# A change to a kernel

A Trainium2 kernel in Tile. Each change is traced through the code before it is run; then its result is given, and at the end why.

## The inputs

From the reference program:

~~~python
D_MODEL = 1024
BATCH = 1
SEQ = 512
DEPTH = 1
D_BRANCH = 512
N_BRANCHES = 3
EPS = 1e-6
GMLP_CHUNK = 128
GMLP_GROUPS = 4
GMLP_GDIM = D_BRANCH // GMLP_GROUPS
GLA_HEADS = 4
GLA_DK = D_BRANCH // 2 // GLA_HEADS
GLA_DV = D_BRANCH // GLA_HEADS
GLA_GATE_RANK = 16
GLA_GATE_TAU = 16.0
GLA_CHUNK = 64
DSA_HEADS = 4
DSA_HDIM = D_BRANCH // DSA_HEADS
DSA_IDX_HEADS = 4
DSA_IDX_DIM = 64
DSA_QBLOCK = 128
DSA_TOPK_MAX = 256
N_BUCKETS = 32
MAX_DISTANCE = 128
N_GROUPS = 4
EXPERTS_PER_GROUP = 4
N_EXPERTS = N_GROUPS * EXPERTS_PER_GROUP
D_EXPERT = 256
TOPK_IN_GROUP = 2
IN_SIZES = (
    D_BRANCH, D_BRANCH,
    GLA_HEADS * GLA_DK, GLA_HEADS * GLA_DK,
    GLA_HEADS * GLA_DV, GLA_HEADS * GLA_DV,
    GLA_GATE_RANK,
    DSA_HEADS * DSA_HDIM, DSA_HEADS * DSA_HDIM, DSA_HEADS * DSA_HDIM,
    DSA_IDX_HEADS * DSA_IDX_DIM, DSA_IDX_DIM, DSA_IDX_HEADS,
    N_BRANCHES * D_MODEL,
)
N_IN = sum(IN_SIZES)
N_META = 16
BLOCK_Q = 128
META_PAD = BLOCK_Q - N_META
def setup_inputs(seed=0):
    out = dict(first_inputs(seed))
    for name, value in second_inputs(seed + 1).items():
        if name != "x":
            out[name + "_2"] = value
    return out
def setup_inputs(seed=0):
    import zlib
    import numpy as np
    out = dict(_drawn_inputs(seed))
    spreads = {}
    factors = {'gmlp_ln_g': 4.503,
     'gmlp_ln_b': 22.964,
     'gmlp_b_s': 2.959,
     'gla_b_gate': 6.052,
     'gla_norm_g': 3.163,
     'dsa_qnorm_g': 8.0,
     'dsa_knorm_g': 8.0,
     'b_branch_gate': 4.775,
     'b_group': 51.369,
     'b_router': 44.499,
     'b_forget_2': 4.888,
     'g_ffn2_post_2': 3.684,
     'rel_bias': 4.629}
    for name, (base, spread) in spreads.items():
        noise = np.random.default_rng([zlib.crc32(name.encode()), seed]).standard_normal(out[name].shape)
        drawn = base * np.exp(spread * noise) if base else spread * noise
        out[name] = __import__('jax').numpy.asarray(drawn.astype(out[name].dtype))
    for name, factor in factors.items():
        out[name] = (out[name] * factor).astype(out[name].dtype)
    return out
~~~

## The kernel

This version passes the check below. Parts that the changes do not touch are left out, as marked.

~~~python
import math
from contextlib import ExitStack
import numpy as np
import concourse.bass as bass
import concourse.tile as tile
from concourse import mybir
from concourse._compat import with_exitstack
import concourse._compat as _compat
def _quiet(msg, *args, **kwargs):
    pass
_compat.warn_once_per_call_stack = _quiet
try:
    _compat.log.warn_once_per_call_stack = _quiet
    bass.log.warn_once_per_call_stack = _quiet
except Exception:
    pass
F32 = mybir.dt.float32
F32R = mybir.dt.float32r
I32 = mybir.dt.int32
AF = mybir.ActivationFunctionType
OP = mybir.AluOpType
AX = mybir.AxisListType
S = 512
D = 1024
KT = 8
EPS = 1e-6
NMETA = 16
L2 = S + NMETA
FF = 2816
FT = FF // 128
VEC = {}
def _vec_layout():
    pos = 0
    for name, n in (
        ("c", 8), ("b_mod", 48), ("g_norm1", 8), ("g_norm2", 8), ("gla_norm_g", 1),
        ("dsa_qnorm_g", 1), ("dsa_knorm_g", 1), ("b_branch_gate", 24),
        ("g_ffn1_pre_2", 8), ("g_ffn1_post_2", 8), ("g_mix_pre_2", 8), ("g_mix_post_2", 8),
        ("g_ffn2_pre_2", 8), ("g_ffn2_post_2", 8), ("conv_w_2", 12),
    ):
        VEC[name] = (pos, n)
        pos += n
    return pos
NVEC = _vec_layout()
def _fm(w):
    k, n = w.shape
    return w.reshape(k // 128, 128, n // 128, 128).transpose(2, 1, 0, 3).reshape(n // 128, 128, k)
def _tm(w):
    k = w.shape[0]
    return w.reshape(k // 256, 2, 128, 512).transpose(0, 2, 1, 3).reshape(k // 256, 128, 1024)
def _t5_buckets(n):
    d = np.arange(n)
    large = 16 + (np.log(np.maximum(d, 16).astype(np.float32) / np.float32(16))
                  / np.float32(math.log(8.0)) * np.float32(16)).astype(np.int32)
    return np.where(d < 16, d, np.minimum(large, 31))
# ... lines 55 to 109 left out
        w = f[f"w_ffn{i}_in_2"][0].reshape(8, 128, 2, FT, 128)
        o[f"wf{i}"] = np.ascontiguousarray(w.transpose(3, 2, 1, 0, 4).reshape(2 * FT, 128, 1024))
        w = f[f"w_ffn{i}_out_2"][0]
        o[f"wo{i}"] = np.ascontiguousarray(
            w.reshape(FT, 128, 8, 128).transpose(2, 1, 0, 3).reshape(8, 128, FF))
    q, k, v, fg, cb, cc, ci, ga, gc = np.split(
        f["w_in_2"][0], np.cumsum([512, 512, 512, 8, 512, 512, 512, 1024]).tolist(), axis=1)
    fp = np.zeros((D, 128), np.float32)
    fp[:, :8] = fg
    parts = [_fm(fp), _fm(q), _fm(k), _tm(v)]
    cc, ci, cb = _fm(cc), _fm(ci), _fm(cb)
    for j in range(4):
        parts += [cc[j:j + 1], ci[j:j + 1], cb[j:j + 1]]
    for b, g in ((f["w_conv_branch_2"][0], gc), (f["w_attn_branch_2"][0], ga)):
        b = b.reshape(4, 128, 4, 2, 128).transpose(2, 1, 3, 0, 4).reshape(4, 128, 1024)
        g = _fm(g)
        for j in range(4):
            parts.append(b[j:j + 1])
            parts.append(g[2 * j:2 * j + 2])
    parts.append(_fm(f["w_out_2"][0]))
    o["wb"] = np.concatenate(parts, 0)
    o["meta"] = np.ascontiguousarray(f["meta_tokens_2"].T.reshape(8, 128, NMETA).transpose(1, 0, 2))
    o["b_forget"] = f["b_forget_2"].reshape(8, 1)
    o["cm"], o["lv"] = _consts()
    return o
def _consts():
    cm = np.zeros((128, 4, 128), np.float32)
    p = np.arange(128)
    cm[p, 0, p] = 1.0
    cm[p, 1, 127 - p] = 1.0
    cm[:, 2, :] = (p[None, :] >= p[:, None])
    cm[:, 3, :] = np.where(p[None, :] <= p[:, None], 0.0, -1e30)
    lv = np.zeros((128, 8, 128), np.float32)
    for i in range(7):
        h = 64 >> i
        s, t = p[:, None] // h, p[None, :] // h
        lv[:, i, :] = ((s % 2 == 0) & (t == s + 1))
    lv[p, 7, p] = 1
    return cm, lv
AHEAD = 250
BEHIND = 600
FETCH = 600
SPLIT = 100
NEG = -3.0e38
TAKEN = -3.4e38
@with_exitstack
def kernel_body(ctx: ExitStack, tc: tile.TileContext, A, out, dbg=None):
    nc = tc.nc
    ve, sc, te, gp, sy = nc.vector, nc.scalar, nc.tensor, nc.gpsimd, nc.sync
    cst = ctx.enter_context(tc.tile_pool(name="cst", bufs=1))
    wst = ctx.enter_context(tc.tile_pool(name="wst", bufs=3))
    psp = ctx.enter_context(tc.tile_pool(name="psp", bufs=4, space=bass.MemoryType.PSUM))
    drp = ctx.enter_context(tc.tile_pool(name="drp", bufs=1, space=bass.MemoryType.DRAM))
    def acc():
        return psp.tile([128, 512], F32, tag="acc", name="acc")
    def aux():
        return psp.tile([128, 512], F32, tag="aux", name="aux", bufs=3)
    def dump(name, ap):
        if dbg is not None and name in dbg:
            sy.dma_start(dbg[name], ap)
    vec = cst.tile([128, NVEC + 5], F32, name="vec")
    sy.dma_start(vec, A["vec"])
    def V(name, i=0, n=1):
        p = VEC[name][0]
        return vec[:, p + i:p + i + n]
    cm = cst.tile([128, 4, 128], F32, name="cm")
    sy.dma_start(cm, A["cm"])
    ident, anti, upper, caus = (cm[:, i, :] for i in range(4))
    io4 = vec[:, NVEC:NVEC + 4]
    slot = vec[:, NVEC + 4:NVEC + 5]
    ones_d = cst.tile([128, 1], F32, name="ones_d")
    ve.memset(ones_d, 1.0 / D)
    ones_h = cst.tile([128, 1], F32, name="ones_h")
    ve.memset(ones_h, 1.0 / 128)
    ones_1 = cst.tile([128, 128], F32, name="ones_1")
    ve.memset(ones_1, 1.0)
    background = []
    def wload(src, n=1024):
        for _ in range(2):
            if background:
                background.pop(0)()
        with tc.high_priority(offset=AHEAD):
            raw = wst.tile([128, 1024], F32, tag="raw", name="raw", bufs=4)
            sy.dma_start(raw[:, :n], src)
            hi = wst.tile([128, 1024], F32R, tag="whi", name="whi")
            sc.activation(hi[:, :n], raw[:, :n], AF.Copy)
            lo = wst.tile([128, 1024], F32R, tag="wlo", name="wlo")
            ve.tensor_tensor(lo[:, :n], raw[:, :n], hi[:, :n].bitcast(F32), OP.subtract)
        return hi, lo
    def split(hi, lo, src):
        sc.activation(hi, src, AF.Copy)
        ve.tensor_tensor(lo, src, hi.bitcast(F32), OP.subtract)
    def mm3(ps, wh, wl, xh, xl, first, last):
        te.matmul(ps, wh, xh, start=first, stop=False)
        te.matmul(ps, wh, xl, start=False, stop=False)
        te.matmul(ps, wl, xh, start=False, stop=last)
    def lin_fm(src, xh, xl, k0=0, kt=KT):
        wh, wl = wload(src)
        ps = acc()
        for k in range(kt):
            c = slice((k0 + k) * 128, (k0 + k + 1) * 128)
            mm3(ps, wh[:, c], wl[:, c], xh[:, k, :], xl[:, k, :], k == 0, k == kt - 1)
        return ps
    def lin_tm(srcs, xh, xl):
        pss = [acc() for _ in range(4)]
        n = 2 * len(srcs)
        for i, src in enumerate(srcs):
            wh, wl = wload(src)
            for j in range(2):
                k = 2 * i + j
                c = slice(j * 512, (j + 1) * 512)
                for t in range(4):
                    r = slice(t * 128, (t + 1) * 128)
                    te.matmul(pss[t], xh[:, k, r], wh[:, c], start=k == 0, stop=False)
                    te.matmul(pss[t], xl[:, k, r], wh[:, c], start=False, stop=False)
                    te.matmul(pss[t], xh[:, k, r], wl[:, c], start=False, stop=k == n - 1)
        return pss
    wa = A["wa"]
    wpos = [0]
    def wnext(n=1, arr=None):
        arr = wa if arr is None else arr
        p = wpos[0]
        wpos[0] += n
        return arr[p] if n == 1 else [arr[p + i] for i in range(n)]
    res = ctx.enter_context(tc.tile_pool(name="res", bufs=1))
    wk = ctx.enter_context(tc.tile_pool(name="wk", bufs=4))
    b1x = ExitStack()
    b1 = b1x.enter_context(tc.tile_pool(name="b1", bufs=1))
    def rtile(name):
        return res.tile([128, KT, L2], F32, name=name, tag="x")[:, :, NMETA:]
    def w(n=512):
        return wk.tile([128, L2], F32, tag="w", name="w")[:, :n]
    def wd(n=512):
        return wk.tile([128, L2], F32, tag="wd", name="wd", bufs=4)[:, :n]
    def small(n, tag, bufs=2):
        return wk.tile([128, n], F32, tag=tag, name=tag, bufs=bufs)
    def s8(name, dt=F32):
        return b1.tile([128, 4, 512], dt, tag="s8", name=name, bufs=10)
    cact = cst.tile([128, 8], F32, name="cact")
# ... lines 249 to 251 left out
    mod = cst.tile([128, 48], F32, name="mod")
    def modulation(macc, i):
        for k in range(8):
            raw = wst.tile([128, 1024], F32, tag="raw", name="raw", bufs=4)
            sy.dma_start(raw, A["wmod"][i, k])
            if k == 0:
                ve.tensor_scalar(macc, raw, cact[:, k:k + 1], None, OP.mult)
            else:
                ve.scalar_tensor_tensor(macc, raw, cact[:, k:k + 1], macc, OP.mult, OP.add)
        ps = aux()
        for j in range(8):
            te.matmul(ps[:, j:j + 1], macc[:, j * 128:(j + 1) * 128], ones_1[:, 0:1], start=True, stop=True)
        ve.tensor_tensor(mod[:, i * 8:(i + 1) * 8], ps[:, :8], V("b_mod", i * 8, 8), OP.add)
    xt = rtile("xt")
    sy.dma_start(xt, A["xT"])
    def rsqrt_cols(dst, st, n, eps=EPS):
        x = small(16, "rq_x")[:, :n]
        t = small(16, "rq_t")[:, :n]
        ve.tensor_scalar(x, st, eps, None, OP.add)
        ve.tensor_scalar(t.bitcast(I32), x.bitcast(I32), 1, None, OP.logical_shift_right)
        ve.tensor_scalar(dst.bitcast(I32), t.bitcast(I32), -1.0, float(0x5F3759DF), OP.mult, OP.add)
        for _ in range(3):
            ve.tensor_tensor(t, dst, dst, OP.mult)
            ve.scalar_tensor_tensor(t, t, -0.5, x, OP.mult, OP.mult)
            ve.scalar_tensor_tensor(dst, t, 1.5, dst, OP.add, OP.mult)
    def sq_sum(st, src, col, first, last, w=w):
        sq = w()
        sc.activation(sq, src, AF.Square)
        for t in range(4):
            te.matmul(st[:, t:t + 1], sq[:, t * 128:(t + 1) * 128], col, start=first and t == 0,
                      stop=last and t == 3)
    def spread(cols, w=w):
        dg = w()
        for t in range(4):
            ve.tensor_scalar(dg[:, t * 128:(t + 1) * 128], ident, cols[:, t:t + 1], None, OP.mult)
        ps = aux()
        te.matmul(ps, ones_1, dg, start=True, stop=True)
        return ps
    def stat():
        return psp.tile([128, 16], F32, tag="st", name="st", bufs=1)
    hh = b1.tile([128, KT, S], F32R, name="hh", tag="hh")
    hl = b1.tile([128, KT, S], F32R, name="hl", tag="hl")
    def mod_norm(xt, hh, hl, g, sh, scl, each=None):
# ... lines 295 to 300 left out
        av = cst.tile([128, 8], F32, name="av" + g)
# ... lines 302 to 309 left out
    for i in (1, 0):
        modulation(b1.tile([128, 1024], F32, tag="t4a", name="macc"), i)
# ... lines 312 to 319 left out
    iw = b1.tile([128, 4, 4], F32, name="iw")
    pw = aux()
    for t in range(4):
        te.matmul(pw[:, t * 4:t * 4 + 4], misc[96:100, t * 128:(t + 1) * 128], ident[96:100, 96:100],
                  start=True, stop=True)
    ve.tensor_copy(iw, pw[:, :16].rearrange("p (a b) -> p a b", a=4))
    gw2 = wd(256)
# ... lines 327 to 329 left out
    lgate = b1.tile([128, 4, 256], F32, tag="t4b", name="lgate")
    for t in range(4):
        pz = aux()
        te.matmul(pz[:, :256], misc[64:80, t * 128:(t + 1) * 128], gw2[64:80, :], start=True, stop=True)
        ve.tensor_tensor(lgate[:, t, :], pz[:, :256], gbg, OP.add)
    rb = cst.tile([32, 4], F32, name="rb")
# ... lines 336 to 338 left out
    pl = aux()
    te.matmul(pl[0:4, :384], rb, bkt[0:32, 0:384], start=True, stop=True)
    line = w()
    ve.tensor_copy(line[0:4, 0:384], pl[0:4, :384])
    linedr = drp.tile([4, 384], F32, name="linedr")
    sy.dma_start(linedr, line[0:4, 0:384])
    dtp = b1.tile([128, 4, 256], F32, tag="t4a", name="dtp")
    for h in range(4):
# ... lines 347 to 349 left out
        pd = aux()
        te.matmul(pd[:, :256], anti, hank[:, 0:256], start=True, stop=True)
        ve.tensor_copy(dtp[:, h, :], pd[:, :256])
    masks = [caus]
    for i in range(1, 4):
        n = (i + 1) * 128
        score = b1.tile([128, 512], F32, tag="mk", name="score", bufs=3)
        for h in range(4):
            b = 64 * (h % 2)
            pr = aux()
            te.matmul(pr[:, :n], iq[b:b + 64, h // 2, i * 128:n], ik[b:b + 64, :n], start=True, stop=True)
            r = wd()
            sc.activation(r[:, :n], pr[:, :n], AF.Relu)
            if h == 0:
                ve.tensor_scalar(score[:, :n], r[:, :n], iw[:, i, h:h + 1], None, OP.mult)
            else:
                ve.scalar_tensor_tensor(score[:, :n], r[:, :n], iw[:, i, h:h + 1], score[:, :n],
                                        OP.mult, OP.add)
        gp.affine_select(out=score[:, i * 128:n], in_=score[:, i * 128:n], compare_op=OP.is_ge,
                         fill=NEG, base=0, pattern=[[-1, 128]], channel_multiplier=1)
        m8 = small(8, "m8")
        with tc.high_priority(offset=-BEHIND):
            for _ in range(16):
                ve.max(out=m8, in_=score[:, :n])
# ... lines 374 to 395 left out
    for i in range(4):
        n = (i + 1) * 128
        py = psp.tile([128, 512], F32, tag="st", name="py", bufs=1)
        for h in range(4):
            pl = aux()
            te.matmul(pl[:, :n], q8[:, h, i * 128:n], k8[:, h, :n], start=True, stop=True)
            lg = wd()
            ve.scalar_tensor_tensor(lg[:, :n], pl[:, :n], 128 ** -0.5, masks[i][:, :n], OP.mult, OP.add)
            a = max(n - 256, 0)
            ve.tensor_tensor(lg[:, a:n], lg[:, a:n], dtp[:, h, 256 - (n - a):], OP.add)
            mx = small(1, "mx")
            ve.tensor_reduce(mx, lg[:, :n], AX.X, OP.max, negate=True)
            sm = small(1, "sm")
            sc.activation(lg[:, :n], lg[:, :n], AF.Exp, bias=mx, accum_out=sm)
# ... lines 410 to 421 left out
    def bg_piece(i, n, k):
        raw, macc = bg[:, k % 3, :], bg[:, 3, :]
        sy.dma_start(raw, A["wmod"][i, k][:, n * 512:(n + 1) * 512])
        if k == 0:
            ve.tensor_scalar(macc, raw, cact[:, k:k + 1], None, OP.mult)
        else:
            ve.scalar_tensor_tensor(macc, raw, cact[:, k:k + 1], macc, OP.mult, OP.add)
        if k == 7:
            ps = aux()
            for j in range(4):
                te.matmul(ps[:, j:j + 1], macc[:, j * 128:(j + 1) * 128], ones_1[:, 0:1], start=True, stop=True)
            m = i * 8 + n * 4
            ve.tensor_tensor(mod[:, m:m + 4], ps[:, :4], V("b_mod", m, 4), OP.add)
    for i in (2, 4, 3, 5):
        for n in range(2):
            for k in range(8):
                background.append(lambda i=i, n=n, k=k: bg_piece(i, n, k))
    def gelu2(dst, ps):
        t = w()
        sc.activation(t, ps, AF.Square)
        ve.tensor_scalar(t, t, 0.044715, 1.0, OP.mult, OP.add)
        ve.tensor_tensor(t, t, ps, OP.mult)
        sc.activation(t, t, AF.Tanh, scale=math.sqrt(2.0 / math.pi))
        ve.scalar_tensor_tensor(dst, t, 1.0, ps, OP.add, OP.mult)
# ... lines 446 to 454 left out
    rc = small(16, "rc")
    rsqrt_cols(rc[:, 0:4], mv.rearrange("p (t two) -> p t two", two=2)[:, :, 1], 4, 4 * EPS)
    gl = s8("gl")
    sy.dma_start(gl[:, 0, :], A["gmlp_ln"][0:1, :].to_broadcast([128, 512]))
# ... lines 459 to 469 left out
    for g in range(4):
        ps = aux()
        for c in range(4):
            te.matmul(ps[:, c * 128:(c + 1) * 128], uv[:, 4 + c, g * 128:(g + 1) * 128],
                      gl[:, 3, g * 128:(g + 1) * 128], start=True, stop=True)
        y = w()
        ve.tensor_tensor(y.rearrange("p (c t) -> p c t", c=4), ps.rearrange("p (c t) -> p c t", c=4),
# ... lines 477 to 479 left out
    lv = cst.tile([128, 8, 128], mybir.dt.uint8, name="lv")
    lvf = wst.tile([128, 1024], F32, tag="raw", name="lvf", bufs=4)
# ... lines 482 to 484 left out
    for i in range(4):
        ps = lin_fm(wnext(), hh, hl)
        sc.activation(gqk[:, i, :], ps, AF.Copy, scale=0.125 if i < 2 else 1.0)
    sr = s8("sr")
    for i in range(4):
# ... lines 490 to 496 left out
    bbh = cst.tile([128, 24], F32, name="bbh")
    ve.tensor_scalar(bbh, V("b_branch_gate", 0, 24), 0.5, None, OP.mult)
    merged = rtile("merged")
    def branch(n, yh, yl, fin=None):
        for j in range(4):
            bh, bl = wload(wnext())
            for i in range(2):
# ... lines 504 to 506 left out
                sc.activation(th, pg, AF.Tanh, bias=bbh[:, n * 8 + m:n * 8 + m + 1], scale=0.5)
                pu = acc()
                for k in range(4):
                    c = slice((i * 4 + k) * 128, (i * 4 + k + 1) * 128)
                    mm3(pu, bh[:, c], bl[:, c], yh[:, k, :], yl[:, k, :], k == 0, k == 3)
                if n == 0:
                    ve.scalar_tensor_tensor(merged[:, m, :], th, 1.0, pu, OP.add, OP.mult)
                else:
                    ve.scalar_tensor_tensor(th, th, 1.0, pu, OP.add, OP.mult)
                    ve.tensor_tensor(merged[:, m, :], merged[:, m, :], th, OP.add)
# ... lines 517 to 527 left out
    for ti in range(2):
        ps = aux()
        for c in range(4):
            te.matmul(ps[:, c * 128:(c + 1) * 128], lgate[:, c, ti * 128:(ti + 1) * 128], upper,
                      start=True, stop=True)
        sc.activation(bcum[:, ti, :], ps, AF.Copy)
    T16 = 1.0 / 16
    kt = b1.tile([128, 4, 256], F32, tag="t4b", name="kt")
    eb = b1.tile([128, 2, 4], F32, name="eb")
    am = s8("am")
    gp.memset(am, 0.0)
    for ti in range(2):
# ... lines 540 to 555 left out
        for lev in range(8):
            if lev < 7:
                h = 64 >> lev
                z = wd()
                z4, b4, q4, k4 = (t.rearrange("p (n two h) -> p n two h", two=2, h=h) for t in (z, b, q, k))
                mid = b4[:, :, 0, h - 1:h].to_broadcast([128, 256 // h, h])
                ve.tensor_tensor(z4[:, :, 0, :], mid, b4[:, :, 0, :], OP.subtract)
# ... lines 563 to 566 left out
                zk = zq = z
            else:
                zk, zq = k, q
            for hd in range(2):
                r = slice(64 * hd, 64 * hd + 64)
                ps = aux()
                for c in range(4):
                    cc = slice(c * 128, (c + 1) * 128)
                    te.matmul(ps[:, cc], zk[r, cc], zq[r, cc], start=True, stop=True)
                ve.copy_predicated(am[:, 2 * ti + hd, :].rearrange("p (c t) -> p c t", c=4),
                                   lv[:, lev, None, :].to_broadcast([128, 4, 128]),
                                   ps.rearrange("p (c t) -> p c t", c=4))
    states = [None]
    for c in range(3):
        ps = aux()
        for hd in range(4):
            te.matmul(ps[64 * (hd % 2):64 * (hd % 2) + 64, (hd // 2) * 128:(hd // 2 + 1) * 128],
                      kt[:, c, hd * 64:(hd + 1) * 64], gv[:, c, hd * 128:(hd + 1) * 128],
                      start=True, stop=True)
        sn = b1.tile([128, 2, 128], F32, name="state", tag="state", bufs=3)
        if c == 0:
            ve.tensor_copy(sn, ps[:, :256].rearrange("p (a d) -> p a d", a=2))
        else:
            for ti in range(2):
                ve.scalar_tensor_tensor(sn[:, ti, :], states[c][:, ti, :], eb[:, ti, c:c + 1],
# ... lines 592 to 594 left out
    gng = cst.tile([128, 1], F32, name="gng")
    ve.tensor_scalar(gng, V("gla_norm_g"), 0.5, None, OP.mult)
    for hd in range(4):
        ps = aux()
        r = slice(64 * (hd % 2), 64 * (hd % 2) + 64)
        for c in range(4):
            cc = slice(c * 128, (c + 1) * 128)
            te.matmul(ps[:, cc], gv[:, c, hd * 128:(hd + 1) * 128], am[:, hd, cc], start=True, stop=c == 0)
            if c:
                te.matmul(ps[:, cc], states[c][r, hd // 2, :], qh[r, hd // 2, cc], start=False, stop=True)
        st = stat()
        sq_sum(st, ps, ones_h, True, True, wd)
        o = wd()
        ve.scalar_tensor_tensor(o, ps, gng, sr[:, hd, :], OP.mult, OP.mult)
# ... lines 609 to 622 left out
    SLOTS = 640 + 256
    disp = drp.tile([SLOTS, 1028], F32, name="disp")
    outr = drp.tile([SLOTS, 1024], F32, name="outr")
    mox = ExitStack()
    mo = mox.enter_context(tc.tile_pool(name="mo", bufs=1))
    def big(name, dt=F32R):
        return mo.tile([128, 4, 1024], dt, tag="big", name=name, bufs=4)
    def hrow():
        return mo.tile([128, 1028], F32, tag="ht", name="ht", bufs=2)
    def mt(name, *shape):
        return mo.tile([128, *shape], F32, name=name)
# ... lines 634 to 637 left out
    hres = res.tile([128, KT, L2], F32, name="hres", tag="x")
# ... lines 639 to 646 left out
    before = mt("before", 128)
    ve.tensor_tensor(before, upper, ident, OP.subtract)
    a2 = cst.tile([128, 8], F32, name="a2")
# ... lines 650 to 655 left out
    hall = mo.tile([128, 4, 1028], F32, name="hall")
    prt = psp.tile([128, 96], F32, tag="st", name="prt", bufs=1)
    tot = w()
    for m in range(KT):
# ... lines 660 to 663 left out
        if m == 0:
            sc.activation(tot, xm, AF.Square)
        else:
            sc.activation(sq, xm, AF.Square)
            if m < KT - 1:
                ve.tensor_tensor(tot, tot, sq, OP.add)
        for t in range(4):
            te.matmul(prt[:, t * 20:t * 20 + 20], xm[:, t * 128:(t + 1) * 128], wra[:, m, :],
                      start=m == 0 and t == 0, stop=False)
        for s_, f in ((tot, m == KT - 2), (sq, m == KT - 1)):
            for t in range(4 if f else 0):
                te.matmul(prt[:, 80 + t:81 + t], s_[:, t * 128:(t + 1) * 128], ones_d, start=False,
                          stop=m == KT - 1 and t == 3)
        pt = aux()
        for t in range(4):
# ... lines 679 to 711 left out
        return m
    goh = mt("goh", 4, 4)
    gm = first_of(lg[:, :, 0:4], goh, "g", 4)
    pp = aux()
    gflat = goh.rearrange("p t g -> p (t g)")
    te.matmul(pp[:, 0:16], ones_1, gflat, start=True, stop=True)
    te.matmul(pp[:, 16:32], before, gflat, start=True, stop=True)
    cp = mt("cp", 8, 4)
    ve.tensor_copy(cp, pp[:, 0:32].rearrange("p (t g) -> p t g", t=8))
    for t in range(1, 4):
        ve.tensor_tensor(cp[:, 4 + t, :], cp[:, 4 + t, :], cp[:, t - 1, :], OP.add)
        ve.tensor_tensor(cp[:, t, :], cp[:, t, :], cp[:, t - 1, :], OP.add)
    cnt, pos = cp[:, 3, :], cp[:, 4:8, :]
    moh, t4 = mt("moh", 4), mt("t4", 4)
    def dot4(dst, a, b):
        ve.tensor_tensor(t4, a, b, OP.mult)
        ve.tensor_reduce(dst, t4, AX.X, OP.add)
    b44 = lambda v: v[:, None, :].to_broadcast([128, 4, 4])
    key, km = mt("key", 4), mt("km", 1)
    ve.scalar_tensor_tensor(key, cnt, 4.0, io4, OP.mult, OP.subtract)
    ve.tensor_reduce(km, key, AX.X, OP.max)
    ve.tensor_scalar(moh, key, km, None, OP.is_equal)
    gidx = mt("gidx", 1)
    dot4(gidx, moh, io4)
    tabi = mo.tile([128, 8], I32, name="tabi")
    tab0 = mo.tile([128, 1], I32, name="tab0")
    ve.tensor_scalar(tab0, gidx, 24.0, None, OP.mult)
    gmm, pid = mt("gmm", 4, 4), mt("pid", 4)
    ve.tensor_tensor(gmm, goh, b44(moh), OP.mult)
    ve.scalar_tensor_tensor(gmm, pos, -4096.0, gmm, OP.add, OP.mult)
    ve.tensor_reduce(pid, gmm, AX.X, OP.add)
    ptk = [wd(256).bitcast(F32R) for _ in range(4)]
    for t in range(4):
        ve.tensor_scalar(ptk[t], io, pid[:, t:t + 1], None, OP.is_equal)
    rcb = w()
    for t in range(4):
        ve.tensor_scalar(rcb[:, t * 128:(t + 1) * 128], ones_1, rc4[:, t:t + 1], None, OP.mult)
    WHY = "the index of a group times its pieces, from a one-hot row"
    SPE = [mybir.EngineType.SP]
    def group_of(ap):
        return nc.values_load(ap, engines=SPE, min_val=0, max_val=72, skip_runtime_bounds_check_because=WHY)
    xd = big("xd").rearrange("p (h a) (b s) -> p h (a b) s", h=2, b=4)
    rawa = big("rawa", F32)
    NROW = 3
    CYC = ["a0", "a1", "a2", "a3"] + ["raw"] * 4 + ["b0", "b1", "b2", "b3"] + ["row"] * NROW
    npc = [0]
    rawb = [None]
    def wraw(src):
        tag = CYC[npc[0] % len(CYC)]
        npc[0] += 1
        if tag == "raw":
            raw = wst.tile([128, 1024], F32, tag=tag, name="raw", bufs=4)
        elif tag == "row":
            raw = mo.tile([128, 1024], F32, tag=tag, name="raw", bufs=NROW)
        else:
            if rawb[0] is None and tag[0] == "b":
                rawb[0] = big("rawb", F32)
            raw = (rawa if tag[0] == "a" else rawb[0])[:, int(tag[1]), :]
        with tc.high_priority(offset=FETCH):
            sy.dma_start(raw, src)
        return raw
    def wsplit(raw):
        with tc.high_priority(offset=SPLIT):
            hi = wst.tile([128, 1024], F32R, tag="whi", name="whi")
            lo = wst.tile([128, 1024], F32R, tag="wlo", name="wlo")
            split(hi, lo, raw)
        return hi, lo
    def piece(g, e, i):
        return A["we"][bass.ds(g + (e * 6 + i), 1)].rearrange("o p c -> (o p) c")
    g0 = group_of(tab0[0:1, 0:1])
    early = [wraw(piece(g0, 0, i)) for i in range(4)]
    ps = aux()
    for t in range(4):
        te.matmul(ps[:, 0:256], rcb[:, t * 128:(t + 1) * 128], ptk[t].bitcast(F32), start=t == 0, stop=t == 3)
    rcrow = w(256)
    sc.activation(rcrow, ps[:, 0:256], AF.Copy)
    for k in range(KT):
        ps = acc()[:, 0:256]
        c = slice(k * 128, (k + 1) * 128)
        for t in range(4):
            te.matmul(ps, xth[:, t, c], ptk[t], start=t == 0, stop=False)
            te.matmul(ps, xtl[:, t, c], ptk[t], start=False, stop=t == 3)
        xn = w(256)
        ve.scalar_tensor_tensor(xn, ps, a2[:, k:k + 1], rcrow, OP.mult, OP.mult)
        sc.activation(xd[:, 0, k, :], xn, AF.Identity, bias=sh2[:, k:k + 1])
        ve.scalar_tensor_tensor(xd[:, 1, k, :], xn, sh2[:, k:k + 1], xd[:, 0, k, :].bitcast(F32), OP.add, OP.subtract)
    tab = mt("tab", 8)
# ... lines 799 to 830 left out
    ve.tensor_reduce(tab[:, 6:7], nov, AX.X, OP.add)
    ve.tensor_copy(tabi[:, 0:7], tab[:, 0:7])
    lt, df = mt("lt", 4, 4), mt("df", 4)
    ve.tensor_tensor(df, base, osl, OP.subtract)
# ... lines 835 to 841 left out
    plci = mo.tile([128, 4], I32, name="plci")
# ... lines 843 to 861 left out
    sc.activation(w2, w2, AF.Exp)
    ve.tensor_scalar(w1, w2, 1.0, None, OP.add)
    ve.reciprocal(w1, w1)
    ve.scalar_tensor_tensor(w1, w1, 0.5, pg, OP.mult, OP.mult)
    ve.tensor_tensor(w2, w2, w1, OP.mult)
    ve.tensor_tensor(o1, o1, w1.to_broadcast([128, 4, 4]), OP.mult)
    ve.tensor_tensor(o2, o2, w2.to_broadcast([128, 4, 4]), OP.mult)
    ve.tensor_tensor(o1, o1, o2, OP.add)
    rows = [mo.tile([128, 1024], F32, tag="row", name=n, bufs=NROW) for n in ("ra2", "rsh2")]
    for cols, r in zip((a2, sh2), rows):
        for n in range(2):
            sc.activation(r[:, n * 512:(n + 1) * 512], spread(cols[:, n * 4:n * 4 + 4]), AF.Copy)
    sct = []
    ve.tensor_copy(hall[:, :, 1024:1028], o1)
    for t in range(4):
        h = hall[:, t, 0:1024]
        ve.scalar_tensor_tensor(h, h, rc4[:, t:t + 1], rows[0], OP.mult, OP.mult)
        ve.tensor_tensor(h, h, rows[1], OP.add)
        sct.append(gp.indirect_dma_start(
            out=disp, out_offset=bass.IndirectOffsetOnAxis(ap=plci[:, t:t + 1], axis=0),
            in_=hall[:, t, :], in_offset=None))
        for u in range(t):
            tc.declare_no_dep(sct[t].ins, sct[u].ins, reason="places are distinct")
    pcb = aux()
    for s in range(2):
        for t in range(4):
            te.matmul(pcb[:, s * 4:s * 4 + 4], ptk[t][:, s * 128:(s + 1) * 128].bitcast(F32), o1[:, t, :],
                      start=t == 0, stop=t == 3)
    cb0 = mt("cb0", 2, 4)
    ve.tensor_copy(cb0, pcb[:, 0:8].rearrange("p (s e) -> p s e", s=2))
    def load_tile(r0):
        xj = hrow()
        gp.dma_start(xj, disp[r0:r0 + 128, :])
        cb = mo.tile([128, 4], F32, tag="cb", name="cb", bufs=3)
        ve.tensor_copy(cb, xj[:, 1024:1028])
        xx = mo.tile([128, 2, KT, 128], F32R, tag="xx", name="xx", bufs=2)
        xh, xl = xx[:, 0], xx[:, 1]
        for n in range(2):
            pt = aux()
            for j in range(4):
                te.transpose(pt[:, j * 128:(j + 1) * 128], xj[:, n * 512 + j * 128:n * 512 + (j + 1) * 128], ident)
            split(xh[:, 4 * n:4 * n + 4, :], xl[:, 4 * n:4 * n + 4, :], pt.rearrange("p (k t) -> p k t", k=4))
        return xh, xl, cb
    def gate_up(raws, tiles, e):
        banks = [aux() for _ in tiles]
        for i, raw in enumerate(raws):
            wh, wl = wsplit(raw() if callable(raw) else raw)
            for j in range(2):
                k = 2 * i + j
                c = slice(j * 512, (j + 1) * 512)
                for ps, (xh, xl, _) in zip(banks, tiles):
                    te.matmul(ps, xh[:, k, :], wh[:, c], start=k == 0, stop=False)
                    te.matmul(ps, xl[:, k, :], wh[:, c], start=False, stop=False)
                    te.matmul(ps, xh[:, k, :], wl[:, c], start=False, stop=k == 7)
        acts = []
        for ps, (_, _, cb) in zip(banks, tiles):
            a = w(256)
            sc.activation(a, ps[:, 0:256], AF.Tanh, scale=0.5)
            ve.scalar_tensor_tensor(a, a, 1.0, ps[:, 0:256], OP.add, OP.mult)
            ve.scalar_tensor_tensor(a, a, cb[:, e:e + 1], ps[:, 256:512], OP.mult, OP.mult)
            acts.append(a)
        return acts
    def down(raws, acts, outs, e):
        parts = []
        for a in acts:
            pt = psp.tile([128, 256], F32, tag="st", name="pat", bufs=1)
            for j in range(2):
                te.transpose(pt[:, j * 128:(j + 1) * 128], a[:, j * 128:(j + 1) * 128], ident)
            ah = mo.tile([128, 2, 128], F32R, tag="ah", name="eah", bufs=2)
            al = mo.tile([128, 2, 128], F32R, tag="al", name="eal", bufs=2)
            split(ah, al, pt.rearrange("p (k t) -> p k t", k=2))
            parts.append((ah, al))
        for k, raw in enumerate(raws):
            wh, wl = wsplit(raw())
            for (ah, al), po in zip(parts, outs):
                for n in range(2):
                    c = slice(n * 512, (n + 1) * 512)
                    f, l = e == 0 and k == 0, e == 3 and k == 1
                    te.matmul(po[n], ah[:, k, :], wh[:, c], start=f, stop=False)
                    te.matmul(po[n], al[:, k, :], wh[:, c], start=False, stop=False)
                    te.matmul(po[n], ah[:, k, :], wl[:, c], start=False, stop=l)
    def store(po, r0):
        ot = hrow()
        for n in range(2):
            sc.activation(ot[:, n * 512:(n + 1) * 512], po[n], AF.Copy)
        sc.dma_start(outr[r0:r0 + 128, :], ot[:, 0:1024])
    def further(j):
        g = group_of(tabi[0:1, 4 + j:5 + j])
        t = load_tile(640 + 128 * j)
        po = [acc(), acc()]
        def rw(e, i):
            raw = wst.tile([128, 1024], F32, tag="raw", name="raw", bufs=4)
            sy.dma_start(raw, piece(g, e, i))
            return raw
        for e in range(4):
            acts = gate_up([lambda i=i: rw(e, i) for i in range(4)], [t], e)
            down([lambda i=i: rw(e, 4 + i) for i in range(2)], acts, [po], e)
        store(po, 640 + 128 * j)
    nover = nc.values_load(tabi[0:1, 6:7], min_val=0, max_val=2,
                           skip_runtime_bounds_check_because="at most two tiles can remain")
    with tc.If(nover > 0):
        further(0)
        with tc.If(nover > 1):
            further(1)
    gs = [g0, None, None, None]
    tiles = [[(xd[:, 0, :, s * 128:(s + 1) * 128], xd[:, 1, :, s * 128:(s + 1) * 128], cb0[:, s, :])
              for s in range(2)], None, None, None]
    outs = [None] * 4
    pend = None
    yts = []
    for p in range(4):
        for e in range(4):
            if e == 0 and p:
                gs[p] = group_of(tabi[0:1, p:p + 1])
            raws = early if p == e == 0 else [lambda i=i: wraw(piece(gs[p], e, i)) for i in range(4)]
            acts = gate_up(raws, tiles[p], e)
            if pend:
                pend()
            if e == 1 and p < 3:
                tiles[p + 1] = [load_tile(256 + 128 * p)]
            def pend(p=p, e=e, acts=acts):
                if e == 0:
                    outs[p] = [[acc(), acc()] for _ in tiles[p]]
                down([lambda i=i: wraw(piece(gs[p], e, 4 + i)) for i in range(2)], acts, outs[p], e)
                if e == 3 and p < 3:
                    for j, po in enumerate(outs[p]):
                        store(po, 128 * j if p == 0 else 128 + 128 * p)
            if p == 3 and e == 1:
                for t in range(4):
                    yts.append(hall[:, t, :])
                    gp.indirect_dma_start(out=hall[:, t, 0:1024], out_offset=None, in_=outr,
                                          in_offset=bass.IndirectOffsetOnAxis(ap=plci[:, t:t + 1], axis=0))
                plast = wd().bitcast(F32R)
                ve.tensor_scalar(plast, spread(plc), slot, None, OP.is_equal)
    banks = {}
    def back(k):
        ps = banks[k] = acc() if k < 2 else aux()
        for t in range(4):
            te.matmul(ps[:, t * 128:(t + 1) * 128], yts[t][:, k * 128:(k + 1) * 128], ident,
                      start=t == 0, stop=False)
    for k in range(5):
        back(k)
    pend()
    xx = mo.tile([128, 2, 1024], F32R, tag="xx", name="oo", bufs=2)
    oh, ol = xx[:, 0], xx[:, 1]
    for n in range(2):
        c = slice(n * 512, (n + 1) * 512)
        split(oh[:, c], ol[:, c], outs[3][0][n])
    def x2(k):
        if k not in banks:
            back(k)
        ps, c = banks[k], slice(k * 128, (k + 1) * 128)
        te.matmul(ps, oh[:, c], plast, start=False, stop=False)
        te.matmul(ps, ol[:, c], plast, start=False, stop=True)
        ve.scalar_tensor_tensor(x1[:, k, :], ps, mod[:, 40 + k:41 + k], x1[:, k, :], OP.mult, OP.add)
    for k in range(KT):
        x2(k)
    mox.close()
    dump("x2", x1)
    toks = [(16, 144), (144, 272), (272, 400), (400, 528), (0, 16)]
    def halves(n):
        return [(0, 264), (264, 528)] if n == L2 else [(0, n)]
    def lin2(outs, xh, xl, n, m=128):
        hs = halves(n)
        pss = [[acc() for _ in hs] for _ in outs]
        nk = sum(k for _, k in outs[0])
        k0 = 0
# ... lines 1029 to 1039 left out
    def sq2(tot, src, k):
        if k == 0:
            sc.activation(tot, src, AF.Square)
        else:
            sq = w(tot.shape[1])
            sc.activation(sq, src, AF.Square)
            ve.tensor_tensor(tot, tot, sq, OP.add)
    def rstd2(tot, n, eps=EPS):
        st = stat()
        ts = toks if n == L2 else [(a - 16, b - 16) for a, b in toks[:4]]
        for t, (a, b) in enumerate(ts):
            a2_ = min(a, n - 128)
# ... lines 1052 to 1059 left out
        for a, b in halves(n):
            ps = aux()
            te.matmul(ps[:, 0:b - a], ones_1, dg[:, a:b], start=True, stop=True)
            out.append((ps, (a, b)))
        return rc, out
    def pre_norm(h, g, uh, ul, n, pool):
        tot = w(n)
        for k in range(KT):
            sc.activation(uh[:, k, :], h[:, k, :], AF.Copy, scale=V(g, k))
            ve.scalar_tensor_tensor(ul[:, k, :], h[:, k, :], V(g, k), uh[:, k, :].bitcast(F32), OP.mult, OP.subtract)
            sq2(tot, h[:, k, :], k)
        rc, rs = rstd2(tot, n)
        row = pool.tile([128, n], F32, name="rsrow", tag="rsrow")
        for ps, (a, b) in rs:
            sc.activation(row[:, a:b], ps[:, 0:b - a], AF.Copy)
        return rc, row
    def post_norm(h, y, tot, g, n, eps):
        _, rs = rstd2(tot, n, eps)
        for k in range(KT):
            t = w(n)
            for ps, (a, b) in rs:
                ve.scalar_tensor_tensor(t[:, a:b], y[:, k, a:b], g[:, k:k + 1], ps[:, 0:b - a], OP.mult, OP.mult)
            ve.tensor_tensor(h[:, k, :], h[:, k, :], t, OP.add)
    def ffn(i, h, n):
        gh = cst.tile([128, 8], F32, name=f"gh{i}")
        ve.tensor_scalar(gh, V(f"g_ffn{i}_post_2", 0, 8), 0.5, None, OP.mult)
        with tc.tile_pool(name=f"ffn{i}", bufs=1) as fp:
            uh = fp.tile([128, KT, n], F32R, name="uh")
            ul = fp.tile([128, KT, n], F32R, name="ul")
            _, rs = pre_norm(h, f"g_ffn{i}_pre_2", uh, ul, n, fp)
            ah = fp.tile([128, FT, n], F32R, name="fah")
            al = fp.tile([128, FT, n], F32R, name="fal")
            for j in range(FT):
                wf = A[f"wf{i}"]
                if j == 0:
                    pa, pb = lin2([[(wf[2 * j], 8)], [(wf[2 * j + 1], 8)]], uh, ul, n)
                else:
                    (pa,) = lin2([[(wf[2 * j], 8)]], uh, ul, n)
                t, t2 = w(n), w(n)
# ... lines 1099 to 1108 left out
            y = fp.tile([128, KT, n], F32, name="fy", tag="uh")
# ... lines 1110 to 1121 left out
    with tc.tile_pool(name="at", bufs=1) as at:
        uh = at.tile([128, KT, L2], F32R, name="auh", tag="uh")
        ul = at.tile([128, KT, L2], F32R, name="aul", tag="ul")
        rc, rs = pre_norm(hres, "g_mix_pre_2", uh, ul, L2, at)
        rr = rs[:, NMETA:]
        def wb1():
            return [(wnext(1, wb), 8)]
        rh, rl = uh[:, :, NMETA:], ul[:, :, NMETA:]
        bf = cst.tile([8, 1], F32, name="bf")
# ... lines 1131 to 1142 left out
        nF = at.tile([8, L2], F32, name="nF")
        ve.tensor_tensor_scan(nF, one8[0:8], fn_[0:8], 0.0, OP.mult, OP.add)
        q8 = at.tile([128, 4, S], F32, name="aq")
# ... lines 1146 to 1148 left out
        k8 = at.tile([128, 4, L2], F32, name="ak")
# ... lines 1150 to 1153 left out
        v8 = at.tile([128, 5, 512], F32, name="av8")
        pss = [acc() for _ in range(4)] + [aux()]
        for i, src in enumerate(wnext(4, wb)):
            wh, wl = wload(src)
            for j in range(2):
                k = 2 * i + j
                c = slice(j * 512, (j + 1) * 512)
                for ps, (a, b) in zip(pss, toks):
                    o = ps[0:b - a, :]
                    te.matmul(o, uh[:, k, a:b], wh[:, c], start=k == 0, stop=False)
                    te.matmul(o, ul[:, k, a:b], wh[:, c], start=False, stop=False)
                    te.matmul(o, uh[:, k, a:b], wl[:, c], start=False, stop=k == 7)
        for t, (ps, (a, b)) in enumerate(zip(pss, toks)):
            sc.activation(v8[0:b - a, t, :], ps[0:b - a, :], AF.Copy, scale=rc[0:b - a, t:t + 1])
        yh = at.tile([128, 4, S], F32R, name="yah2")
        yl = at.tile([128, 4, S], F32R, name="yal2")
        for h in range(8):
            r = slice(64 * (h % 2), 64 * (h % 2) + 64)
            se = at.tile([8, 128], F32, name="se2", tag="se2", bufs=2)
            ve.tensor_copy(se, ident[0:8, h:h + 1].to_broadcast([8, 128]))
            fr = at.tile([128, L2], F32, name="fr", tag="fr", bufs=2)
            for a, b in ((0, 264), (264, 528)):
                ps = aux()
                te.matmul(ps[:, 0:264], se, nF[:, a:b], start=True, stop=True)
                sc.activation(fr[:, a:b], ps[:, 0:264], AF.Copy)
            py = psp.tile([128, 512], F32, tag="st", name="py", bufs=1)
            for i in range(4):
                n = NMETA + (i + 1) * 128
                qi = q8[r, h // 2, i * 128:(i + 1) * 128]
                lg = wd(L2)
                for a, b in ([(0, n)] if n <= 512 else [(0, 264), (264, 528)]):
                    ps = aux()
                    te.matmul(ps[:, 0:b - a], qi, k8[r, h // 2, a:b], start=True, stop=True)
                    ve.scalar_tensor_tensor(lg[:, a:b], ps[:, 0:b - a], 0.125, fr[:, a:b], OP.mult, OP.add)
                ve.tensor_tensor(lg[:, n - 128:n], lg[:, n - 128:n], caus, OP.add)
                mx = small(1, "mx")
                ve.tensor_reduce(mx, lg[:, :n], AX.X, OP.max, negate=True)
                sm = small(1, "sm")
                sc.activation(lg[:, :n], lg[:, :n], AF.Exp, bias=mx, accum_out=sm)
# ... lines 1193 to 1201 left out
                ptm = at.tile([16, 128], F32, name="ptm", tag="ptm", bufs=2)
                ve.tensor_copy(ptm, pm[0:16, 0:128])
                o = py[r, i * 128:(i + 1) * 128]
                vc = slice(h * 64, (h + 1) * 64)
                te.matmul(o, v8[0:16, 4, vc], ptm, start=True, stop=False)
                for j in range(i + 1):
                    te.matmul(o, v8[:, j, vc], pts[:, j * 128:(j + 1) * 128], start=False, stop=j == i)
            split(yh[r, h // 2, :], yl[r, h // 2, :], py[r, :])
        dump("yattn", yh.bitcast(F32))
        ch = at.tile([128, 4, S], F32R, name="ych2")
        cl = at.tile([128, 4, S], F32R, name="ycl2")
# ... lines 1213 to 1227 left out
        mg = at.tile([128, KT, S], F32, name="mg2", tag="mg")
        for n, (xh, xl) in enumerate(((ch, cl), (yh, yl))):
            for j in range(4):
                bh, bl = wload(wnext(1, wb))
                for i in range(2):
# ... lines 1233 to 1236 left out
                    sc.activation(th, th, AF.Tanh, scale=0.5)
                    pu = acc()
                    for k in range(4):
                        c = slice((i * 4 + k) * 128, (i * 4 + k + 1) * 128)
                        mm3(pu, bh[:, c], bl[:, c], xh[:, k, :], xl[:, k, :], k == 0, k == 3)
                    if n == 0:
                        ve.scalar_tensor_tensor(mg[:, m, :], th, 1.0, pu, OP.add, OP.mult)
                    else:
                        ve.scalar_tensor_tensor(th, th, 1.0, pu, OP.add, OP.mult)
                        ve.tensor_tensor(mg[:, m, :], mg[:, m, :], th, OP.add)
        mh = at.tile([128, KT, S], F32R, name="mh2", tag="uh")
        ml = at.tile([128, KT, S], F32R, name="ml2", tag="ul")
        for k in range(KT):
            split(mh[:, k, :], ml[:, k, :], mg[:, k, :])
        y = at.tile([128, KT, S], F32, name="my2", tag="mg")
# ... lines 1252 to 1260 left out
def kernel(**inputs):
    import concourse.bacc as bacc
    from concourse.bass_utils import run_bass_kernel_spmd
    arrays = _prep(inputs)
    nc = bacc.Bacc("TRN2", target_bir_lowering=False, num_devices=1)
    feeds, aps = {}, {}
    for name, a in arrays.items():
        a = np.ascontiguousarray(a)
        feeds[f"in_{name}_dram"] = a
        aps[name] = nc.dram_tensor(f"in_{name}_dram", a.shape, mybir.dt.from_np(a.dtype),
                                   kind="ExternalInput").ap()
    out = nc.dram_tensor("out_0_dram", (128, KT, S), F32, kind="ExternalOutput").ap()
    with tile.TileContext(nc) as tc:
        kernel_body(tc, aps, out)
    r = run_bass_kernel_spmd(nc, [feeds], core_ids=[0])
# ... lines 1276 to 1278 left out
~~~

## The check

Each version is built for the chip and then run in the instruction-level simulator with its race detector on. The run must end, and the outputs must be finite and agree with the reference within bounds. A version can fail by a data race, a semaphore race, a deadlock, NaN or inf, wrong values, a read of memory that it has not written, or a refusal by the build. The simulator fills memory that was never written with NaN and refuses most reads of bytes that still belong to an earlier tile. Tile gives a tile its slot at its first write; tiles of one tag take their slots in the order in which the code first writes them, while other ready work may be reordered; a deadlock over slots is found when the kernel is built.

## Change 1, to the kernel above

~~~diff
--- before.py
+++ after.py
@@ -150,6 +150,7 @@
 BEHIND = 600
 FETCH = 600
 SPLIT = 100
+WHEN = (0, 2)
 NEG = -3.0e38
 TAKEN = -3.4e38
 @with_exitstack
@@ -948,7 +949,7 @@
     def further(j):
         g = group_of(tabi[0:1, 4 + j:5 + j])
         t = load_tile(640 + 128 * j)
-        po = [acc(), acc()]
+        po = [aux(), aux()]
         def rw(e, i):
             raw = wst.tile([128, 1024], F32, tag="raw", name="raw", bufs=4)
             sy.dma_start(raw, piece(g, e, i))
@@ -957,12 +958,6 @@
             acts = gate_up([lambda i=i: rw(e, i) for i in range(4)], [t], e)
             down([lambda i=i: rw(e, 4 + i) for i in range(2)], acts, [po], e)
         store(po, 640 + 128 * j)
-    nover = nc.values_load(tabi[0:1, 6:7], min_val=0, max_val=2,
-                           skip_runtime_bounds_check_because="at most two tiles can remain")
-    with tc.If(nover > 0):
-        further(0)
-        with tc.If(nover > 1):
-            further(1)
     gs = [g0, None, None, None]
     tiles = [[(xd[:, 0, :, s * 128:(s + 1) * 128], xd[:, 1, :, s * 128:(s + 1) * 128], cb0[:, s, :])
               for s in range(2)], None, None, None]
@@ -971,13 +966,20 @@
     yts = []
     for p in range(4):
         for e in range(4):
+            if (p, e) == WHEN:
+                nover = nc.values_load(tabi[0:1, 6:7], min_val=0, max_val=2,
+                                       skip_runtime_bounds_check_because="at most two tiles can remain")
+                with tc.If(nover > 0):
+                    further(0)
+                    with tc.If(nover > 1):
+                        further(1)
             if e == 0 and p:
                 gs[p] = group_of(tabi[0:1, p:p + 1])
             raws = early if p == e == 0 else [lambda i=i: wraw(piece(gs[p], e, i)) for i in range(4)]
             acts = gate_up(raws, tiles[p], e)
             if pend:
                 pend()
-            if e == 1 and p < 3:
+            if e == 2 and p < 3:
                 tiles[p + 1] = [load_tile(256 + 128 * p)]
             def pend(p=p, e=e, acts=acts):
                 if e == 0:
~~~

### Trace

1. The diff, hunk by hunk.
 - Hunk 1 adds the module constant `WHEN = (0, 2)`. It touches no buffer.
 - Hunk 2 makes `further` take `po` from `aux()` (tag `aux`, 3 PSUM banks) instead of `acc()` (tag `acc`, 4 banks).
 - Hunk 3 removes the `nover` load and both `tc.If` blocks from in front of the piece loop.
 - Hunk 4 puts them at the top of trip (0, 2), before its `gate_up`. It also moves `load_tile(256 + 128 * p)` from `e == 1` to `e == 2` (tags `ht`, `cb`, `xx`, `aux`).

2. Python scope first. `WHEN` is global and defined before the function. `further` has its own `e`, `t` and `g`, so its `for e in range(4)` does not alter the outer `e`. `pend` binds `p=p, e=e, acts=acts`, so its lambdas see the right values. The lambdas in `raws` close over the outer `p`, `e`, but `gate_up` calls them at once. The test `(p, e) == WHEN` is true exactly once, so the overflow tiles are emitted once.

3. The state on reaching (0, 2).
 - Trip (0,0): `gate_up(early, ...)` takes two `aux` and produces two `w` acts; `pend` is None.
 - Trip (0,1): `gate_up` takes two `aux` and two more `w`. Then `pend()` for (0,0) runs `outs[p] = [[acc(), acc()] for _ in tiles[p]]`, with two tiles, hence four `acc` banks, opened by start `e == 0 and k == 0`.
 - Those four stay open until `e == 3 and k == 1` and are read in `store`. At (0,2) all four `acc` slots are therefore held. Would `further` wait for a fifth? No: `po = [aux(), aux()]` asks for none, and neither `load_tile` nor `gate_up` calls `acc()`.

4. Count `aux` inside `further(0)`, three slots, slot given at first write. `load_tile` writes two `pt`, each read by `split` and then free. `gate_up` for e=0 has one tile, so one bank, read by the Tanh and the two `scalar_tensor_tensor` lines. `po[0]` and `po[1]` get their first write in `down` for e=0, after that bank in code order, so the order is bank, po0, po1: three at most. For e=1 `gate_up` needs one more while both `po` are held: 2 + 1 = 3, available once the e=0 bank has been read. Its readers need only that bank and SBUF operands, never a later tile. e=2 is the same, and e=3 ends with `stop=l`. `store` reads both and frees them.

5. Does `further(1)` inside the nested If find free slots? It needs `aux` in `load_tile` after `store(po, 640)`. All readers of the first `po` pair are the two `sc.activation` lines of that store, in front of the nested If. Once they have run, three slots are free. Could slots inside an If be returned only at its end? `further(0)` alone writes 2 + 4 gate and transpose `aux` tiles over three slots, which requires their release inside the block. No extra slot is needed.

6. `aux` tiles live from outside the block: the two banks of (0,1)'s `gate_up` are read by that trip's acts, before the If, and depend on nothing later. The old `load_tile` at e=1 now comes after the If, so its transposes add none. The maximum in the block stays 3.

7. Accumulation bits. The four `acc` groups remain open across the block while `po` groups start. The Trainium skill's PSUM page says that a start clears the bits over one 2 KiB bank in the written quadrants. Every `[128, 512]` F32 tile fills a bank of its own, so a start in an `aux` bank leaves the `acc` bits alone. Each `po[n]` opens with `start=f` over 512 columns, the gates' start flags hit other banks, and the transposes of `down` go to the `st` bank. The sums of (0,0) in `outs[0]` remain intact until (0,1) adds to them.

8. SBUF slots in the block.
 - `w`, 4 slots: acts of (0,1) hold two, because their `down` comes after the If. `further` makes one per e, released after its transposes: 3 live, and a fourth if the next gate starts early. The transposes that free them use `st`, one slot, whose reader is `split`. The chain moves.
 - `ht`, 2: `xj`, then `ot`. No outside row is live, since the first `store` of the main path comes at (1,0).
 - `xx`, 2: one in `further(0)`, one in `further(1)`. `tiles[0]` lies in `xd`.
 - `cb`, 3: one per overflow tile.
 - `ah`/`al`, 2: the pair of (0,0) is used up by its `down` before the block.

9. The `raw` slots and the `CYC` ring. Early takes a0..a3. (0,1)'s gate takes the four `raw`. (0,0)'s down takes b0, b1. Then the block's `rw` uses tag `raw` without moving `npc`. (0,2)'s gate takes b2, b3, row, row, and (0,1)'s down takes row and a0. Are the four ring `raw` tiles still held when `rw` starts? Their only readers are the splits in (0,1)'s gate, before the block, so they free without it. Fetches after the block with offset `FETCH` may be ready early, but these use `rawb`, `row` and `rawa`, which `rw` does not need. The next ring use of `raw` follows `rw` in code, so first writes keep that order. `rawb` got its first write at b0, before the If.

10. Moved `load_tile`. For p=0 it is emitted in (0,2) after `pend()` of (0,1); the first reader is `gate_up(raws, tiles[1], 0)` at (1,0), two trips later. For p=1, `tiles[1]` and `tiles[2]` hold both `xx`. At (2,2), `tiles[3]` takes the slot of `tiles[1]`, last read at (1,3). For p=3 nothing is loaded, and `oo` is first written after (3,3). `aux` beside it: each `pt` is short-lived, and the gates of the next trip take at most two. No hold crosses.

11. Data of the block. `disp` is written by the four scatters before the loop, and rows 640 and up are read after them as before. `tabi[:, 0:7]` is written by `ve.tensor_copy` before `values_load`, and columns 4 to 6 are in range. `outr` rows 640.. are stored at (0,2), while the gather `in_=outr` is emitted at (3,1), so the writes still precede it and the tile dependency orders them. Main stores touch rows 0 to 511 (p=0: 0 and 128; p=1: 256; p=2: 384), disjoint. Places for uncomputed rows come from lines left out and are unchanged.

12. Registers: `g0` is used on both sides of the block (`gs[0]` for e=2, 3), and it already had to survive the If in the old placement. Inner `group_of` loads make other values. The operands of `po` are legal: matmul writes PSUM, ScalarE copies it to SBUF, and GpSimd only starts DMAs.

13. Weighing. The riskiest new access is the pair of accumulators in `aux`, leaving one bank for four gates per tile. It closes by `banks = [aux() for _ in tiles]` with a single tile and reads that end before `down`, so the peak is exactly three. The open `acc` groups across the If close by separate banks. No step produced a fault; what remains is how the scheduler handles an If with held slots. The forecast is a pass.

Verdict before the run: it passes the check (chance of passing: 88 in 100).

### Result

The version deadlocked.

~~~text
DeadlockException: Deadlock detected!
Tile w_5274 (needed by I-5200, BassTileConditionalBlock from kernel.py::972) is waiting for a slot of tag 'w' (without tag= or offset=, a tile's tag is its name) of pool 'wk' (bufs=4); only 2 of that tag's slots are held (by w_5132, w_5136), but this control-flow block can't start until as many are free as its body uses.
If the tiles on a line above must be live at the same time, raise bufs= for their tag or give some of them another tag.
  line 1275, in kernel: with tile.TileContext(nc) as tc:
~~~

## Trying a fix

The message says that the conditional block cannot start: its body uses tag `w` of pool `wk` (`bufs=4`), and `w_5132` and `w_5136` hold two slots. These are the two acts of `gate_up` in trip (0,1); their `down` is `pend()` of (0,1), called in trip (0,2) after the block. The body makes eight `w` tiles, one per `gate_up` in each `further`. A block starts only when as many of a tag's slots are free as its body uses, at most the tag's `bufs`; here this claim exceeds the two free, and the `down` of their holders comes behind the block. Step 8 counted the body's live tiles but not the slots that must be free together before the block starts. The move to `WHEN` set this off. A repair must give the body slots free at entry. The four `wd` slots serve: `ptk` is last read by `pcb`, and `plast` comes at (3,1). Order and overlap stay.

~~~diff
--- before.py
+++ after.py
@@ -904,5 +904,5 @@
             split(xh[:, 4 * n:4 * n + 4, :], xl[:, 4 * n:4 * n + 4, :], pt.rearrange("p (k t) -> p k t", k=4))
         return xh, xl, cb
-    def gate_up(raws, tiles, e):
+    def gate_up(raws, tiles, e, w=w):
         banks = [aux() for _ in tiles]
         for i, raw in enumerate(raws):
@@ -956,5 +956,5 @@
             return raw
         for e in range(4):
-            acts = gate_up([lambda i=i: rw(e, i) for i in range(4)], [t], e)
+            acts = gate_up([lambda i=i: rw(e, i) for i in range(4)], [t], e, wd)
             down([lambda i=i: rw(e, 4 + i) for i in range(2)], acts, [po], e)
         store(po, 640 + 128 * j)
~~~

The body then takes no `w` slot, so the two acts of (0,1) may stay held. It claims at most four `wd`, all released before it by the printed lines, and both tags have equal tile size, so no space is added. The other body tags (`raw`, `whi`, `wlo`, `aux`, `st`, `ht`, `xx`, `cb`, `ah`, `al`) have no printed tile held across the block. The remaining risk is a hidden holder or an ordering fault at the new place. Chance of passing: 85 in 100.

The patched version passed the check.

The run confirms that the block can start once its acts come from `wd`, and the check passes; the patched version was not run on a chip. The patch cures the fault for the check. It keeps the block at (0, 2), the accumulators in `aux` and the later `load_tile`. The overflow acts now share four slots with `plast`, written later at (3, 1). That no left-out line holds a `wd` tile across the block was an assumption; the pass shows that enough `wd` slots were free for the block to start.

## Why change 1 failed

The deciding rule comes from the message: a control-flow block starts only when as many slots of a tag are free as its body uses. The exact figure for `w` is not printed, only that two free slots are too few. The passing kernel had the same `a = w(256)`, but its If stood before the piece loop, where no act of the main path existed yet.

On a chip. The build stops while the instructions are being ordered, so no program exists and nothing reaches a chip.

The trace in hindsight. Step 8 went wrong: "`w`, 4 slots: acts of (0,1) hold two ... 3 live, and a fourth if the next gate starts early ... The chain moves." The two held tiles were found correctly. What was assumed without checking is that the If can start with only two `w` slots free, as straight-line code can.

The printed code gave the warning: four `w(256)` calls in `further(0)` alone against two free slots, with the only release in `pend()` behind the block. The number of calls is not itself the claim: the two calls of `further` make eight such tiles over a tag of four slots, and the passing kernel's block could start.

Step 5 asked whether slots inside an If are returned late, but only for `aux` and only within the block. It never put the entry condition to each tag held across the block. Step 13 then named the `aux` accumulators as the riskiest access and said that "No step produced a fault", passing over the tag with two slots already held. The ring count in step 9 stands.

To carry over. When a `tc.If` is moved into the middle of a software pipeline, list for each tag the tiles written before it and still read after it. Compare the slots that remain with what the whole body takes of that tag, at most the tag's `bufs`, since the block starts only when that many are free together.
